# Transformer block: RWKV mixing, latent attention and gated feed-forward with Strassen products

A Trainium2 kernel in Tile, and a series of changes to it. Each change is traced through the code, then its result is given.

The kernel runs RWKV heads and latent attention as generator jobs that share the PE, sends their outputs through DRAM tiles, and then runs a gated feed-forward with two layer norms. Operands are split into high and low F32R parts, and `strassen` builds the up projection and most of the down projection from seven products of half-size blocks, while `plain` does the last part directly. NT-wide SBUF tiles of the feed-forward come from the tag `fs` with `N_F` slots, narrow temporaries from `ev` with 8, and PSUM results from 8 banks. The framework records every read and write of a tile and generates the semaphores. A slot passes on once all accesses to its tile are done, and in the tail `manual_schedule` fixes the order of PE and VectorE as written.

## The inputs

The reference program's inputs, by name, type and shape:

~~~text
x_prompt: float32 [1, 128, 2048]
x_sample: float32 [1, 512, 2048]
cache_ckv: float32 [1, 1, 128, 256]
cache_krope: float32 [1, 1, 128, 64]
state_wkv_fwd: float32 [1, 1, 16, 64, 64]
state_wkv_bwd: float32 [1, 1, 16, 64, 64]
c: float32 [1, 2048]
c_ctx: float32 [2048]
w_mod: float32 [1, 2048, 12288]
b_mod: float32 [1, 12288]
w_in: float32 [1, 2048, 4160]
q_norm_g: float32 [1, 512]
kv_norm_g: float32 [1, 256]
w_uq: float32 [1, 512, 1536]
w_uk: float32 [1, 256, 1024]
w_uv: float32 [1, 256, 1024]
tok_shift_mu: float32 [1, 3328]
w0_fwd: float32 [1, 1024]
w_up_fwd: float32 [1, 64, 1024]
a0_fwd: float32 [1, 1024]
a_up_fwd: float32 [1, 64, 1024]
w0_bwd: float32 [1, 1024]
w_up_bwd: float32 [1, 64, 1024]
a0_bwd: float32 [1, 1024]
a_up_bwd: float32 [1, 64, 1024]
g_up: float32 [1, 128, 1024]
k_k: float32 [1, 1024]
k_a: float32 [1, 1024]
r_k: float32 [1, 1024]
gn_g: float32 [1, 1024]
gn_b: float32 [1, 1024]
w_out: float32 [1, 2048, 2048]
ln1_g: float32 [1, 2048]
ln1_b: float32 [1, 2048]
w_ffn_gate: float32 [1, 2048, 5632]
w_ffn_up: float32 [1, 2048, 5632]
w_ffn_down: float32 [1, 5632, 2048]
ln2_g: float32 [1, 2048]
ln2_b: float32 [1, 2048]
~~~

## The kernel

This version passes the check below. Parts that the changes do not touch are left out, as marked.

~~~python
import math
from contextlib import ExitStack
import concourse.bass as bass
import concourse.tile as tile
from concourse import mybir
from concourse._compat import with_exitstack
F32 = mybir.dt.float32
F32R = mybir.dt.float32r
AF = mybir.ActivationFunctionType
ALU = mybir.AluOpType
AX = mybir.AxisListType
PSUM = bass.MemoryType.PSUM
P = 128
NS = 512
NP = 128
NT = NS + NP
HN = NT // 2
NK = NT + NP
HK = NK // 2
D = 2048
KT = D // P
FF = 5632
NFF = FF // P
NPAIR = 8
C = 64
NCH = NT // C
NWIN = 33
ALPHA = 2.0 ** 0.25
LN_EPS = 1e-5
RMS_EPS = 1e-6
GN_EPS = 64e-5
EXPH = math.exp(-0.5)
VEC = {}
# ... lines 34 to 38 left out
NV = _off
CST = {}
# ... lines 41 to 45 left out
NC_ = _off
N_S = 12
N_E = 3
N_W = 6
N_RAW = 3
GROUPS = ((0, 2), (2, 2), (4, 4), (8, 4), (12, 4))
N_PART = 3
TURN = 0.5
W_HOP = 2.4
M_HOP = 4.9
FIRST = (8.0, 7.0, 6.0)
RANK_R = 0
RANK_S = 1
RANK_W = 2
RANK_A = 3
RANK_Q = 3
RANK_M = 4
HOPS = ({"load": 3.73, "pow": 3.84, "kk": 1.18, "dec": 1.25, "prep": 1.68, "vr": 2.17, "tv": 0.36, "bk": 0.36, "gram": 1.35,
# ... lines 64 to 68 left out
         "bon0": 0.94, "bon": 0.36, "cen0": 0.0, "cen": 0.51, "ysq": 0.71, "pow2": 3.84, "gup0": 0.0, "gup": 0.36,
         "rms": 2.33, "krs": 7.15, "rope": 0.6, "sc": 0.0, "turn": 0.0, "val": 0.0})
N_WS = 2
ATT_POS = 23
N_A = 18
N_K = 12
N_F = 63
N_Q = 4
N_R = 10
NORM0 = "V"
NORM1 = "V"
N_PRE = 6
DONE0 = 0
E_OFF = 1
SP_END = 12
DONE1 = 0
LAST = 6
N_BOTH = 3
NORM3 = "V"
class Tensor:
    def __init__(self, eng):
        self.eng, self.now = eng, 0.0
    def matmul(self, out, lhsT, rhs, start, stop, share=1.0):
        n = 1
        for s in rhs.shape[1:]:
            n *= s
        k, m = lhsT.shape[0], lhsT.shape[-1]
        if rhs.dtype == F32R and n >= 256:
            t = n
        else:
            t = 4 * max(n, 16) * (0.25 if m <= 32 and n > 64 else 0.7 if m <= 32 else 0.8 if m <= 64 else 1.0)
        self.now += share * t / 2400.0
        self.eng.matmul(out, lhsT, rhs, start=start, stop=stop)
    def transpose(self, out, x, ident):
        self.now += 0.11
        self.eng.transpose(out, x, ident)
class Job:
    def __init__(self, gen, rank):
        self.gen, self.rank, self.ready, self.done, self.result = gen, rank, 0.0, False, None
class Jobs:
    def __init__(self, pe):
        self.pe, self.live = pe, []
    def spawn(self, gen, rank):
        job = Job(gen, rank)
        job.ready = self.pe.now
        self.live.append(job)
        return job
    def step(self):
# ... lines 117 to 126 left out
        except StopIteration as e:
            job.done, job.result = True, e.value
            self.live.remove(job)
    def run(self, until=None):
        while self.live and not (until and until.done):
            self.step()
@with_exitstack
def step_kernel(ctx: ExitStack, tc: tile.TileContext, a: dict, o: dict, upto: int = 99, npairs: int = NPAIR, dbg=None):
    nc = tc.nc
    HOP = dict(HOPS[0])
    V, A, G, DMA = nc.vector, nc.scalar, nc.gpsimd, nc.sync
    T = Tensor(nc.tensor)
    cp = ctx.enter_context(tc.tile_pool(name="cp", bufs=1))
    sctx = ExitStack()
    sp = sctx.enter_context(tc.tile_pool(name="sp", bufs=1))
    acc_ps = sctx.enter_context(tc.tile_pool(name="accps", bufs=2, space=PSUM))
    m_ps = sctx.enter_context(tc.tile_pool(name="mps", bufs=3, space=PSUM))
    dram = ctx.enter_context(tc.tile_pool(name="dram", bufs=1, space=bass.MemoryType.DRAM))
    uid = [0]
    def nm(s):
        uid[0] += 1
        return f"{s}_{uid[0]}"
    def tile_(name, n, tag, bufs, dtype=F32):
        return sp.tile([P, n], dtype, tag=tag, name=nm(name), bufs=bufs)
    rctx = ExitStack()
    rp = rctx.enter_context(tc.tile_pool(name="rp", bufs=1))
    def rtile(name, n, tag, bufs, dtype=F32):
        return rp.tile([P, n], dtype, tag=tag, name=nm(name), bufs=bufs)
    def slot(name, dtype=F32):
        return rtile(name, NT, "s", N_S, dtype)
    def edge(name):
        return tile_(name, 644, "e", N_E)
    def half5(name):
        return rtile(name, 512, "h5", 4)
    def small(name, n=16):
        return tile_(name, n, "sm", 16)
    def acc():
        return acc_ps.tile([P, 2, 512], F32, tag="acc", name=nm("acc"))
    def mps():
        return m_ps.tile([P, 512], F32, tag="m", name=nm("m"))
    def xps():
        return m_ps.tile([P, 512], F32, tag="x", name=nm("x"), bufs=1)
    vec = cp.tile([P, NV], F32, name="vec")
    DMA.dma_start(out=vec, in_=a["vecs"])
    cst = sp.tile([P, CST["rot"][0]], F32, name="cst")
    DMA.dma_start(out=cst, in_=a["consts"][:, :CST["rot"][0]])
    def vcol(name, i=0, n=1):
        return vec[:, VEC[name][0] + i: VEC[name][0] + i + n]
    def con(name):
        return cst[:, CST[name][0]: CST[name][0] + CST[name][1]]
    ident = con("ident")
    mhalf = cp.tile([P, 16], F32, name="mhalf")
    G.memset(mhalf, -0.5)
    def tt(eng, out, x, y, op):
        eng.tensor_tensor(out=out, in0=x, in1=y, op=op)
    def ts(eng, out, x, s1, s2=None, op0=ALU.mult, op1=ALU.add):
        if s2 is None:
            eng.tensor_scalar(out=out, in0=x, scalar1=s1, scalar2=None, op0=op0)
        else:
            eng.tensor_scalar(out=out, in0=x, scalar1=s1, scalar2=s2, op0=op0, op1=op1)
    def stt(out, x, s, y, op0, op1):
        V.scalar_tensor_tensor(out=out, in0=x, scalar=s, in1=y, op0=op0, op1=op1)
    def act(out, x, f, bias=0.0, scale=1.0):
        A.activation(out, x, f, bias=bias, scale=scale)
    def derived(name, src, n, s1, s2):
        t = cp.tile([P, n], F32, name=name)
        ts(V, t, src, s1, s2)
        return t
# ... lines 195 to 200 left out
    def load_raw(src):
        raw = tile_("raw", 512, "raw", N_RAW)[:, :src.shape[-1]]
        DMA.dma_start(out=raw, in_=src)
        return raw
# ... lines 205 to 211 left out
    def split_x(x, mk, n=NT):
        hi, lo = mk("xh", F32R), mk("xl", F32R)
        A.copy(hi[:, :n], x)
        tt(V, lo[:, :n], x, hi[:, :n].bitcast(F32), ALU.subtract)
        return hi, lo
    def mm3(ps, w, cols, x, first, last):
        (wh, wl), (xh, xl) = w, x
        for i, (ww, xx) in enumerate(((wh, xh), (wh, xl), (wl, xh))):
# ... lines 220 to 223 left out
    def granule(ps, w, g, xs):
        for k in range(4):
            kt = g * 4 + k
            yield from mm3(ps, w, k * P, xs[kt], kt == 0, kt == len(xs) - 1)
    class Weights:
        def __init__(self, srcs):
            self.srcs = iter(srcs)
            self.raw, self.ahead = None, None
            self.get()
            self.get()
# ... lines 234 to 238 left out
    def big(ps, ws, xs):
        for g in range(len(xs) // 4):
            yield from granule(ps, ws.get(), g, xs)
    def tiles(srcs, n, g0=0):
        return (src[g0 + g] for src in srcs for g in range(n))
    def run(gen):
        for _ in gen:
            pass
    def pv(ps):
        return ps[:, :, :HN]
    def sv(s):
        return s[:, :NT].rearrange("p (h n) -> p h n", h=2)
    mod = cp.tile([P, 96, 2], F32, name="mod")
    rms_s = cp.tile([P, 10], F32, name="rms_s")
# ... lines 253 to 263 left out
    def wmod_ahead(n):
        for k in range(0, KT, 4):
            raw = hp.tile([P, 2048], F32, tag="wm4", name=nm("wm4"), bufs=1).rearrange("p (k c) -> p k c", k=4)
# ... lines 267 to 297 left out
    def mcol(kind, kt, cond):
        return mod[:, kind * 16 + kt, cond: cond + 1]
    def modulate(x, h, mk, ks, kc, kt):
        ts(V, h[:, :NS], x[:, :NS], mcol(kc, kt, 0), mcol(ks, kt, 0))
        ts(V, h[:, NS:NT], x[:, NS:NT], mcol(kc, kt, 1), mcol(ks, kt, 1))
        return split_x(h[:, :NT], mk)
    hctx = ExitStack()
    hp = hctx.enter_context(tc.tile_pool(name="hp", bufs=1))
    ct = hp.tile([P, KT, 2], F32, name="ct")
    DMA.dma_start(out=ct, in_=a["cT"])
    cs = hp.tile([P, 2 * KT + 30], F32, name="cs")
    G.memset(cs, 0.0)
    ctt = hp.tile([P, KT, 2], F32, name="ctt")
# ... lines 311 to 313 left out
    def hslot(name, dtype=F32):
        return hp.tile([P, NT], dtype, tag="hs", name=nm(name), bufs=32)
    rkv_d = [[dram.tile([P, NT], F32, name=f"rkv{i}{j}") for j in range(3)] for i in range(npairs)]
    att_d = [dram.tile([P, NT], F32, name=f"att{j}") for j in range(7)]
    mix_d = [dram.tile([P, NT], F32, name=f"mix{j}") for j in range(16)]
    def long(name):
        return rtile(name, 2 * NT, "w", N_W)
# ... lines 321 to 334 left out
    xw, xa, xl = (rp.tile([P, NT], F32R, name=n) for n in ("xw", "xa", "xl"))
    sg_d = dram.tile([P, NT], F32, name="sg_d")
# ... lines 337 to 352 left out
    def shifted(f, p0, p1, mk=edge):
        i, j = divmod(f - 2, 3)
        for cols, t in token_shift(p0, p1, f, mk):
            DMA.dma_start(out=rkv_d[i][j][:, cols], in_=t)
        done["pair"] = (f - 1) // 3
# ... lines 358 to 434 left out
    def rows(h):
        return slice(64 * h, 64 * h + 64)
    def ch(t):
        return t.rearrange("p (c t) -> p c t", t=C)
    def cc(e):
        return slice(e * C, e * C + C)
    def hrow(h):
        return rows(1 - h)
    def wide(name):
        return rtile(name, 2 * NT, "w", N_W).rearrange("p (c b t) -> p c b t", b=2, t=C)
    def h10(t):
        return t.rearrange("p (c t) -> p c t", t=32)
    nd_bufs = [rp.tile([P, 512], F32, name=f"nd{i}") for i in range(1)]
    u_bufs = [rp.tile([P, NT], F32, name=f"uf{i}") for i in range(1)]
# ... lines 449 to 529 left out
    SPL = ((0, 384), (384, 256))
    def stat_cols(sq, rhs, n, bank=mps):
        ps = bank()
        for c in range(5):
            T.matmul(ps[:, c * n: c * n + n], sq[:, c * P: c * P + P], rhs, start=True, stop=True)
        return ps
    def spread(st, n, ps2=None):
        outs = []
        w_ = P // n
        for q, (c0, w) in enumerate(SPL):
            ps = mps() if ps2 is None else ps2[:, q, :]
            for j in range(w // P):
                c = c0 // P + j
                for e in range(n):
                    lhs = st[:, c * n + e: c * n + e + 1].broadcast_to([P, w_])
                    T.matmul(ps[w_ * e: w_ * e + w_, j * P: j * P + P], lhs, ident, start=True, stop=True)
            outs.append(ps)
        return outs
    def rpow(src, n, eps, scale, floor=False):
        st = small("st")
        if floor:
# ... lines 551 to 556 left out
    SEG = (slice(0, 384), slice(384, NT))
    CHS = (slice(0, 6), slice(6, NCH))
    def turn(v, s, j):
        return v if s == j else v[..., ::-1]
# ... lines 561 to 691 left out
    EG = ((0, 4), (4, 4), (8, 2))
# ... lines 693 to 700 left out
        def lanes(e):
            return [q + e for q in first] + ([(4, 0)[j] + e] if e < 2 else [])
        def both(t, h, e):
            return t[rows(h), first[0] + e: first[1] + e + 1: gap, h, :]
        def lane2(t, h):
            return t[rows(h), :2 * C].rearrange("p (d v) -> p d v", v=C)
# ... lines 707 to 780 left out
    HV = [slice(0, HN), slice(HN, NT)]
# ... lines 782 to 819 left out
    def rwkv():
        def start(i):
# ... lines 822 to 825 left out
            return sh, u
        def beside_first(i, sh, last):
            if last:
                yield from rwkv_post(*last)
            return sh, (yield from rwkv_decays(i, 1, sh))
        def beside_second(i, sh):
            yield from rwkv_bonus(i, sh)
            if i + 1 < npairs:
                return (yield from start(i + 1))
# ... lines 835 to 850 left out
    def wmods(first):
        yield first
        for n in range(8, 24):
            yield from wmod_chunk(n, wmod_ahead(n))
# ... lines 855 to 858 left out
    if upto >= 3:
        wm = jobs.spawn(wmods(mods), RANK_W)
    jobs.run(mg)
    if upto >= 3:
        for job in (wm, *stats):
            jobs.run(job)
    hctx.close()
    if upto < 3:
        jobs.run()
        order.close()
        if dbg and "rw" in dbg:
            t = edge("dbg")
            DMA.dma_start(out=t[:, :NT], in_=mix_d[8])
            DMA.dma_start(out=dbg["rw"], in_=t[:, :NT])
        rctx.close()
        return
    HOP.update(HOPS[1])
    SCALE = 1.0 / math.sqrt(192.0)
    actx = ExitStack()
    ap_ = actx.enter_context(tc.tile_pool(name="ap", bufs=1, reuse_waits="tile"))
    def aslot(name, dtype=F32):
        return ap_.tile([P, NT], dtype, tag="as", name=nm(name), bufs=N_A)
    def kslot(name, dtype=F32):
        return ap_.tile([P, NK], dtype, tag="ak", name=nm(name), bufs=N_K)
    def rms(j0, n, gname, mk):
        raw = []
        for j in range(n):
            t = mk("araw")
            DMA.dma_start(out=t[:, :NT], in_=att_d[j0 + j])
            raw.append(t)
        yield HOP["rms"]
        pss = spread(rms_s[:, 0:5] if j0 == 0 else rms_s[:, 5:10], 1, acc())
        for j in range(n):
            for (c0, w), ps in zip(SPL, pss):
                stt(raw[j][:, c0: c0 + w], raw[j][:, c0: c0 + w], vcol(gname, j), ps[:, :w], ALU.mult, ALU.mult)
        return raw
    def attention():
        qn = [split_x(t, aslot) for t in (yield from rms(0, 4, "qg", aslot))]
        ckv = yield from rms(4, 2, "kvg", kslot)
        cks = []
        for j in range(2):
            c = ckv[j]
            A.copy(c[:, NT:NK], c[:, NS:NT])
# ... lines 902 to 904 left out
            A.copy(hi, c)
            tt(V, lo, c, hi.bitcast(F32), ALU.subtract)
            cks.append((hi, lo))
        del ckv, c
        cosn, sinn = edge("cos"), edge("sin")
        DMA.dma_start(out=cosn[:, :NS], in_=a["rope"][0])
        DMA.dma_start(out=sinn[:, :NS], in_=a["rope"][1])
        rot = ap_.tile([P, P], F32, name="rot")
# ... lines 913 to 1005 left out
        heads = {}
        def prepare(hd):
            if hd % 2 == 0:
                qx = yield from rope_part()
                vs = yield from values_of_pair()
            else:
                qx, vs = (heads[hd - 1][n] for n in ("qx", "vs"))
            q = yield from nope_part()
            k = yield from keys()
            yield HOP["sc"]
            heads[hd] = dict(q=q, qx=qx, k=k, vs=vs, vS=vs[hd % 2], out=aslot("att"))
        def product(ps, hd, qs, ks):
            hh = heads[hd]
            (qh, ql), (kh, kl), qx = hh["q"], hh["k"], hh["qx"][hd % 2]
            for l, r, n in ((qh[:, qs], kh[:, ks], 0), (qh[:, qs], kl[:, ks], 1), (ql[:, qs], kh[:, ks], 2),
                            (qx[:, qs], krh[:, ks], 3), (qx[:, qs], krl[hd % 2][:, ks], 4)):
                T.matmul(ps, l, r, start=n == 0, stop=n == 4)
        def scores(hd, qb):
            ps = acc()
            for hf in range(2):
                product(ps[:, hf, :HN], hd, slice(qb * P, qb * P + P), slice(hf * HN, hf * HN + HN))
                yield 0.0
            p = aslot("P")
            rc = softmax(pv(ps), sv(p))
            ts(G, p, p, rc, 0.0)
            return p
        def prompt_scores(hd):
# ... lines 1033 to 1036 left out
            p = hh["pp"] = ap_.tile([P, 2 * P], F32, tag="pp", name=nm("pp"), bufs=1)
            rc = softmax(ps[:, :P].unsqueeze(1), p[:, :P].unsqueeze(1))
            ts(G, p[:, :P], p[:, :P], rc, 0.0)
        def prompt_turn(hd):
            p = heads[hd]["pp"]
            ps = mps()
            T.transpose(ps[:, :P], p[:, :P], ident)
            A.copy(p[:, P:2 * P], ps[:, :P])
        def prompt_values(hd):
            hh = heads[hd]
            ps = mps()
# ... lines 1048 to 1058 left out
        def values(hd, qb, pt):
            hh = heads[hd]
            qs = slice(qb * P, qb * P + P)
            if qb == 0:
                hh["po"] = xps()
            for c in range(5):
                T.matmul(hh["po"][:, qs], hh["vS"][:, c * P: c * P + P], pt[:, c * P: c * P + P], start=c == 0, stop=c == 4)
            if qb == 3:
                A.copy(hh["out"][:, :NS], hh["po"])
                DMA.dma_start(out=mix_d[hd], in_=hh["out"])
        yield from prepare(0)
        ps_ = [(yield from scores(0, 0)), (yield from scores(0, 1))]
        for n in range(32):
            hd, qb = divmod(n, 4)
            yield 3.0 if n + 2 >= 32 else HOP["turn"]
            pt = turned(ps_.pop(0))
            yield 0.0
            if qb == 1 and hd < 7:
                yield from prepare(hd + 1)
            if n + 2 < 32:
                ps_.append((yield from scores(*divmod(n + 2, 4))))
            if qb < 3:
                (prompt_scores, prompt_turn, prompt_values)[qb](hd)
            yield 1.5 if n + 2 >= 32 else HOP["val"]
            values(hd, qb, pt)
            yield 0.0
    jobs.spawn(attention(), RANK_A)
# ... lines 1086 to 1097 left out
    fp = ctx.enter_context(tc.tile_pool(name="fp", bufs=1, reuse_waits="tile"))
    b_ps = ctx.enter_context(tc.tile_pool(name="bps", bufs=8, space=PSUM, reuse_waits="tile"))
    def ftile(name, n, tag, bufs, dtype=F32):
        return fp.tile([P, n], dtype, tag=tag, name=nm(name), bufs=bufs)
    def fslot(name, dtype=F32):
        return ftile(name, NT, "fs", N_F, dtype)
    def tmp(name, dtype=F32):
        return ftile(name, HN, "ev", 8, dtype)
    def bank():
        return b_ps.tile([P, 512], F32, tag="b", name=nm("b"))
    idn = fp.tile([P, P], F32, name="idn")
    DMA.dma_start(out=idn, in_=a["consts"][:, CST["ident"][0]: CST["ident"][0] + P])
    one = fp.tile([P, P], F32, name="one")
    G.memset(one, 1.0)
    H1, H2 = slice(0, HN), slice(HN, NT)
    def split_to(x, hi, lo):
        A.copy(hi, x)
        tt(V, lo, x, hi.bitcast(F32), ALU.subtract)
    def operands(n, first, eng=V, early=None):
        out = [None] * n
        def second(b1, b2, e=None):
            if e:
                p1, h2_, l2_ = e
                tt(V, b1[:, H1], b1[:, H2], b1[:, H1], ALU.subtract)
                split_to(b2[:, H2], h2_[:, H2], l2_[:, H2])
            else:
                p1, h2_, l2_ = fslot("p1", F32R), fslot("p2", F32R), fslot("p2", F32R)
                split_to(b1[:, H1], p1[:, H1], p1[:, H2])
                tt(G, b1[:, H1], b1[:, H2], b1[:, H1], ALU.subtract)
                split_to(b2, h2_, l2_)
            tt(V, b1[:, H2], b2[:, H2], b1[:, H2], ALU.subtract)
            return b1, b2, p1, h2_, l2_
        def third(b1, b2, p1, h2_, l2_):
            ht, lt, hu, lu = fslot("t1", F32R), fslot("t1", F32R), fslot("t2", F32R), fslot("t2", F32R)
            split_to(b1, ht, lt)
            tt(eng, b2[:, H2], b2[:, H2], b1[:, H1], ALU.subtract)
            tt(eng, b2[:, H1], b2[:, H1], b2[:, H2], ALU.subtract)
            split_to(b2, hu, lu)
            return {1: (p1[:, H1], p1[:, H2]), 2: (h2_[:, H1], l2_[:, H1]), 3: (h2_[:, H2], l2_[:, H2]),
                    5: (ht[:, H1], lt[:, H1]), 7: (ht[:, H2], lt[:, H2]), 6: (hu[:, H2], lu[:, H2]), 4: (hu[:, H1], lu[:, H1])}
        for t in range(n + 2):
            if t < n:
                out[t] = first(t)
            if 0 <= t - 1 < n:
                out[t - 1] = second(*out[t - 1], *([early[t - 1]] if early else []))
            if 0 <= t - 2 < n:
                out[t - 2] = third(*out[t - 2])
        return out
    ORDER = (1, 7, 5, 6, 4, 2, 3)
    class Quads:
        def __init__(self, gen):
            self.gen = gen(self)
            self.buf, self.beside, self.first = [], None, []
            for _ in range(N_Q - 1):
                self.push()
# ... lines 1153 to 1158 left out
        def get(self):
            self.push()
            return self.buf.pop(0)
# ... lines 1162 to 1166 left out
        def split(self, r):
# ... lines 1168 to 1170 left out
            return hi, lo
        def plain(self, srcs):
            raw, self.first = self.first, []
            for src in srcs:
                raw.append(self.load(src))
                if len(raw) > 4:
                    yield self.split(raw.pop(0))
            for r in raw:
                yield self.split(r)
        def units(self, pairs, begun, follow):
            nxt = None
            for n, src in enumerate(pairs):
                ng = src.shape[1]
                gs = range(ng)
                q = nxt or {}
                nxt = {}
                for k in (0, 2, 3, 1):
                    for g in gs:
                        if (k, g) not in q:
                            q[k, g] = self.load(src[k, g])
                def ahead(k):
                    if n + 1 < len(pairs):
                        for g in range(pairs[n + 1].shape[1]):
                            nxt[k, g] = self.load(pairs[n + 1][k, g])
                    elif follow:
                        self.first.append(self.load(follow.pop(0)))
                for g in gs:
                    if n >= begun:
                        yield self.split(q[0, g])
                for g in gs:
                    s3 = ftile("raw", 512, "raw", N_R)[:, :src.shape[-1]]
                    tt(G, s3, q[0, g], q[2, g], ALU.subtract)
                    yield self.split(s3)
                for g in gs:
                    tt(V, q[2, g], q[2, g], q[3, g], ALU.add)
                    yield self.split(q[2, g])
                for g in gs:
                    tt(V, q[0, g], q[2, g], q[0, g], ALU.subtract)
                    del q[2, g]
                    yield self.split(q[0, g])
                ahead(2)
                for g in gs:
                    yield self.split(q.pop((3, g)))
                ahead(3)
                for g in gs:
                    if n >= begun:
                        yield self.split(q[1, g])
                    tt(G, q[1, g], q[1, g], q.pop((0, g)), ALU.subtract)
                ahead(0)
                for g in gs:
                    yield self.split(q.pop((1, g)))
                ahead(1)
    def product(qs, ops, ng, m):
        npr = len(ops) // ng
        ps = bank()[:, :HN]
# ... lines 1226 to 1233 left out
        return ps
    def begin(qs, ops, ng, out, u1):
        A.copy(u1, product(qs, ops, ng, 1))
        out(0, 0, product(qs, ops, ng, 2), u1)
    def strassen(qs, ops, ng, out, u1=None, beside=None):
        bk = {}
        for m in [m for m in ORDER if m > 2 or u1 is None]:
            ps = bk[m] = product(qs, ops, ng, m)
            if m == 1:
                u1 = tmp("u1")
                A.copy(u1, ps)
            elif m == 6:
                u2, u3 = tmp("u2"), tmp("u3")
                tt(V, u2, ps, u1, ALU.add)
                tt(V, u3, bk[7], u2, ALU.add)
                out(1, 1, bk[5], u3)
                tt(V, u2, bk[5], u2, ALU.add)
            elif m in (2, 3, 4):
                out(*{2: (0, 0, ps, u1), 4: (1, 0, ps, u3), 3: (0, 1, ps, u2)}[m])
            if beside:
                next(beside, None)
    def plain(qs, ops, ng, halves, out, beside=()):
        npr = len(ops) // ng
        for m in range(2):
            ps = [bank()[:, :HN] for _ in halves]
            for q in range(2):
                for g in range(ng):
                    wh, wl = qs.get()
                    for k in range(npr):
                        cs_ = slice(k * P, k * P + P)
                        for t, n in zip(ps, halves):
                            xh, xl_ = ops.plain(g * npr + k, q, n)
                            for i, (w, x) in enumerate(((wh, xh), (wh, xl_), (wl, xh))):
                                T.matmul(t, w[:, cs_], x, start=q + g + k + i == 0,
                                         stop=q == 1 and i == 2 and k == npr - 1 and g == ng - 1)
                    if beside:
                        next(beside, None)
            for t, n in zip(ps, halves):
                out(m, n, t, None)
    def gated(kind, f, zz):
        def out(m, n, ps, u):
            c = u if ps is None else ps if u is None else tmp("c")
            if c is not ps and c is not u:
                tt(V, c, ps, u, ALU.add)
            for o_, w, cnd in ((0, 192, 0), (192, 128, 1)) if n else ((0, HN, 0),):
                z = zz[m][:, n * HN + o_: n * HN + o_ + w]
                stt(z, c[:, o_: o_ + w], mcol(kind, f + m, cnd), z, ALU.mult, ALU.add)
        return out
    class Norm:
        def __init__(self, c0=0, w=NT, p=P, rooms=None):
            self.cols, self.w, self.p, self.c = slice(c0, c0 + w), w, p, None
            self.rooms = rooms
        def temp(self, name):
            return (fslot if self.w > HN else tmp)(name)
        def add(self, z, later=None, eng=G):
            z = z[:, self.cols]
            if self.c is None:
                self.c, self.s1, self.s2 = (r[:, self.cols] for r in self.rooms or [fslot(n_) for n_ in ("nc", "ns1", "ns2")])
                for c in range(0, self.w, HN):
                    ps = bank()
                    T.matmul(ps[:, :HN], one, z[:, c: c + HN], start=True, stop=True)
                    act(self.c[:, c: c + HN], ps[:, :HN], AF.Copy, scale=1.0 / P)
                tt(V, self.s1, z, self.c, ALU.subtract)
                act(self.s2, self.s1, AF.Square)
            else:
                d, q = self.temp("nd"), self.temp("nq")
                tt(V, d, z, self.c, ALU.subtract)
                act(q, d, AF.Square)
                tt(eng, self.s1, self.s1, d, ALU.add)
                if later is None:
                    tt(V, self.s2, self.s2, q, ALU.add)
                else:
                    later.append(lambda: tt(V, self.s2, self.s2, q, ALU.add))
        def total(self):
            ps = bank()[:, :self.w]
            T.matmul(ps, one, self.s1, start=True, stop=True)
            return ps
        def sums(self, total=None):
            p = self.p
            out = bank(), bank()
            for ps, sq in zip(out, (self.s1, self.s2)):
                for c in range(5):
                    T.matmul(ps[:p, c: c + 1], sq[:, c * p: c * p + p], one[:, 0:1], start=True, stop=True)
            ps = self.total() if total is None else total
            self.mean = self.s1
            stt(self.mean, ps, -1.0 / D, self.c, ALU.mult, ALU.subtract)
            return out
        def stats(self, a1, a2, eps):
            p = self.p
            m1, m2, v, rs = (ftile(n_, 8, "st", 8)[:p, :5] for n_ in ("m1", "m2", "v", "rs"))
            ts(V, m1, a1[:p, :5], -1.0 / D, 0.0)
            tt(V, m2, m1, m1, ALU.mult)
            stt(v, a2[:p, :5], 1.0 / D, m2, ALU.mult, ALU.subtract)
            ts(V, v, v, 1.0, eps)
            tt(G, rs, v, mhalf[:p, :5], ALU.pow)
            return rs
        def spread(self, rs):
            p, self.rstd = self.p, self.s2
            ps = bank()
            for q in range(5):
                T.matmul(ps[:, q * p: q * p + p], rs[:, q: q + 1].broadcast_to([p, P]), idn[:p, :p], start=True, stop=True)
            A.copy(self.rstd, ps[:, :self.w])
        def done(self, eps):
            self.spread(self.stats(*self.sums(), eps))
        def apply(self, z, how):
            z = z[:, self.cols]
            if how != "T":
                tt(G if how == "G" else V, z, z, self.mean, ALU.add)
                tt(V, z, z, self.rstd, ALU.mult)
                return
            for c in range(0, self.w, HN):
                hs = slice(c, c + HN)
                ps = bank()[:, :HN]
                T.matmul(ps, idn, z[:, hs], start=True, stop=False)
                T.matmul(ps, one[0:1, :], self.mean[0:1, hs], start=False, stop=True)
                tt(V, z[:, hs], ps, self.rstd[:, hs], ALU.mult)
    NF2 = NFF // 2
    h_d = [[dram.tile([P, NT], F32, name=f"hd{j}{n}") for n in range(7)] for j in range(NF2)]
    z_d = [[dram.tile([P, NT], F32, name=f"zd{c}{j}") for j in range(16)] for c in range(5)]
# ... lines 1353 to 1355 left out
    w_pairs += [a["w_down4"][j][:, c: c + 1] for c in range(4) for j in range(8)]
    w_pairs += [a["w_down"][j] for j in range(8)]
    def sequence(q):
        def granules():
            for n in range(2):
                for f in range(KT):
                    for g in range(4):
                        for j in range(4) if n + f == 0 else ():
                            if j == 1:
                                yield a["w_out"][f][g]
                            mixed(4 * g + j, 0)
                        if n + f:
                            yield a["w_out"][f][g]
            for w in w_pairs[:N_PRE]:
                for k in range(2):
                    for g in range(2):
                        yield w[k, g]
        yield from q.plain(granules())
        last = [w[k, g] for w in w_pairs[-8:] + w_pairs[N_BOTH - 8:] for k in range(4) for g in range(2)]
        yield from q.units(w_pairs[:-8], N_PRE, last)
        yield from q.plain(last)
    def loaded(src, name):
        t = fslot(name)
        DMA.dma_start(out=t, in_=src)
        return t
    hg, hb = ftile("hg", 32, "hg", 1).rearrange("p (f c) -> p f c", c=2), ftile("hb", 32, "hb", 1).rearrange("p (f c) -> p f c", c=2)
    for c in range(2):
        sc, sh = mod[:, 64:80, c], mod[:, 48:64, c]
        tt(V, hg[:, :, c], sc, vcol("ln1g", 0, 16), ALU.mult)
        tt(V, hb[:, :, c], sc, vcol("ln1b", 0, 16), ALU.mult)
        tt(V, hb[:, :, c], hb[:, :, c], sh, ALU.add)
    def hidden(f, n):
        z = z1[f]
        norms[n].apply(z, (NORM0, NORM1)[n][f % len((NORM0, NORM1)[n])])
        hs = (H1, H2)[n]
        DMA.dma_start(out=z_d[0][f][:, hs], in_=z[:, hs])
        if dbg and "x2" in dbg:
# ... lines 1393 to 1452 left out
    ms.clear()
    def hidden1(i):
        for f in (2 * i, 2 * i + 1):
            hidden(f, 1)
# ... lines 1457 to 1460 left out
        def out(m, n, ps, u):
            t = s[m][:, n * HN: n * HN + HN]
            tt(V, t, ps, u, ALU.add)
            act(t, t, AF.Silu)
        return out
    def up(s):
        def out(m, n, ps, u):
            t, c = s[m][:, n * HN: n * HN + HN], tmp("c")
            tt(V, c, ps, u, ALU.add)
            tt(G, t, t, c, ALU.mult)
        return out
    def stored(i, b1, b2):
        def put(n, x, hi, lo):
            split_to(x, hi, lo)
            for q, t in enumerate((hi, lo)):
                DMA.dma_start(out=h_d[i][n + q], in_=t.bitcast(F32))
# ... lines 1477 to 1496 left out
    class Fetch:
        def __init__(self, k0, n):
            self.k0, self.t, self.room, self.count = k0, [[None] * 7 for _ in range(n)], 0, 0
            self.every, self.turn = 2, 0
            kinds = ((0, 1), (2, 3)) if k0 == NF2 - LAST else ((0,), (1, 2), (3, 4), (5, 6))
            self.order = [(i, m) for q in kinds for i in range(n) for m in q]
        def __len__(self):
            return len(self.t)
# ... lines 1505 to 1509 left out
        def step(self):
            self.turn += 1
            if self.turn % self.every == 0 and self.count < min(self.room, len(self.order)):
                self.fetch()
        def operand(self, i, m):
# ... lines 1515 to 1518 left out
            return (t[0][:, H1], t[0][:, H2]) if q == 0 else (t[q][:, hs], t[q + 1][:, hs])
        def plain(self, i, q, n):
            t = self.t[i]
            while t[2 * q + 1] is None:
                self.fetch()
            return tuple(x[:, (H1, H2)[n]] for x in t[2 * q: 2 * q + 2])
        def released(self, n):
            self.every = 1
            for m in ORDER:
                self.room += n * {1: 1, 5: 2, 4: 2, 3: 2}.get(m, 0)
                yield
    begun, beside = [], None
    ops = [{1: (e[0][:, H1], e[0][:, H2]), 2: (e[1][:, H1], e[2][:, H1])} for e in early]
    for w in range(N_PRE):
        if w % 2 == 0:
            s, u1 = [fslot("s"), fslot("s")], fslot("u1")
            begun.append((s, u1))
        begin(qs, ops, 2, (gate, up)[w % 2](s), u1[:, (H1, H2)[w % 2]])
        if w == DONE1:
            norms[1].done(LN_EPS / ALPHA ** 2)
    ops = operands(8, hidden1, V, early)
    del early
    if upto < 5:
        return
    loads = ExitStack()
    fetch = Fetch(0, 4)
    for j in range(NF2):
        if j == NF2 - 1:
            loads.enter_context(tc.manual_schedule(engines={mybir.EngineType.SP}))
        s, u1 = begun.pop(0) if begun else ([fslot("s"), fslot("s")], None)
        for w, out in enumerate((gate(s), up(s))):
            if w and j == NF2 - 1:
                qs.beside, beside = fetch, fetch.released(8)
            strassen(qs, ops, 2, out, None if u1 is None else u1[:, (H1, H2)[w]], beside=beside)
            if w == 0:
                for _ in beside or ():
                    pass
                beside = None
        beside = stored(j, *s)
        del s, u1
    del ops
    rooms = [fslot(n_) for n_ in ("nc", "ns1", "ns2")]
    norms = [Norm(n * HN, HN, 64, rooms) for n in range(2)]
    def finish(f, n):
        z, hs = z1[f], (H1, H2)[n]
        norms[n].apply(z, NORM3)
        act(z[:, hs], z[:, hs], AF.Identity, bias=vcol("ln2b", f), scale=vcol("ln2g", f))
        DMA.dma_start(out=o["yT"][f][:, hs], in_=z[:, hs])
    z1 = []
    k0 = 0
    sizes = (4, 1), (4, 1), (4, 1), (4, 1), (6, 2)
    ahead, behind, last = {}, [], beside
    def sums_ahead(c, j):
        z = ahead[c, j] = [loaded(z_d[c][f], "z") for f in (2 * j, 2 * j + 1)]
        if c == 0:
            for f, t in zip((2 * j, 2 * j + 1), z):
                act(t, t, AF.Identity, bias=vcol("ln1b", f), scale=vcol("ln1g", f))
    def sums_behind():
        while behind:
            c, f, t = behind.pop(0)
            DMA.dma_start(out=z_d[c + 1][f], in_=t)
    def moved(c, j, n):
        rel = fetch.released(n) if fetch and j == 7 else None
        for k in range(len(ORDER)):
            if k == 4:
# ... lines 1584 to 1592 left out
    for c, (npr, ng) in enumerate(sizes):
# ... lines 1594 to 1597 left out
        for j in range(8):
# ... lines 1599 to 1602 left out
            strassen(qs, ops, ng, gated(5, 2 * j, z), beside=beside)
            for _ in beside:
                pass
            behind += [(c, 2 * j + m, z[m]) for m in range(2)]
            del z
        del ops
    def summed(n, j):
        if j:
            for z in z1[2 * j - 2 * (j == 1): 2 * j + 2]:
                norms[n].add(z)
    for j in range(8):
        if j == 1:
            loads.close()
        z = ahead.pop((4, j))
        if j == 0:
            sums_behind()
        if j < 7:
            sums_ahead(4, j + 1)
        plain(qs, ops, ng, (1, 0) if j < N_BOTH else (1,), gated(5, 2 * j, z))
        z1 += z
        del z
        summed(1, j)
        if j < N_BOTH:
            summed(0, j)
    order = ExitStack()
    order.enter_context(tc.manual_schedule(engines={mybir.EngineType.PE, mybir.EngineType.DVE}))
    def second_half():
        for k in range(36):
            if k == 4:
                sums = norms[1].sums()
            elif k == 6:
                rs = norms[1].stats(*sums, LN_EPS / ALPHA ** 2)
            elif k == 11:
                norms[1].spread(rs)
            elif k > 11 and k % 3 != 2:
                finish((k - 12) // 3 * 2 + k % 3, 1)
            while later:
                later.pop(0)()
            yield
    later = []
    beside = second_half()
    for j in range(N_BOTH, 8):
        plain(qs, ops, ng, (0,), gated(5, 2 * j, z1[2 * j: 2 * j + 2]), beside)
        for z in z1[2 * j: 2 * j + 2]:
            norms[0].add(z, later, V if j == 7 else G)
    run(beside)
    while later:
        later.pop(0)()
    del ops
    last = norms[0]
    rs = last.stats(*last.sums(last.total()), LN_EPS / ALPHA ** 2)
    centred = []
    for f in range(KT):
        z = z1[f][:, H1]
        if f % 3 < 2:
            tt(V, z, z, last.mean, ALU.add)
            centred.append(z)
            continue
        ps = bank()[:, :HN]
        T.matmul(ps, idn, z, start=True, stop=False)
        T.matmul(ps, one[0:1, :], last.mean[0:1, :], start=False, stop=True)
        centred.append(ps)
        if f == 2:
            last.spread(rs)
    for f in range(KT):
        z = z1[f][:, H1]
        tt(V, z, centred[f], last.rstd, ALU.mult)
        if f % 4 == 2:
            ts(V, z, z, vcol("ln2g", f), vcol("ln2b", f))
        else:
            act(z, z, AF.Identity, bias=vcol("ln2b", f), scale=vcol("ln2g", f))
        DMA.dma_start(out=o["yT"][f][:, H1], in_=z)
    order.close()
def _constants():
    import numpy as np
    c = np.zeros((P, NC_), np.float32)
    def put(name, m):
        c[:, CST[name][0]: CST[name][0] + CST[name][1]] = m
    put("ident", np.eye(P))
    s = np.arange(P)[:, None] % C
    t = np.arange(C)[None, :]
    put("gmask", np.concatenate([s < t, s <= t], 1))
    t32, s32 = (np.arange(P) % 32)[:, None], np.arange(32)[None, :]
    put("lmask", (t32 >= 16) & (s32 < 16))
    put("par", np.stack([np.arange(P) % 2 == 0, np.arange(P) % 2 == 1], 1))
    hd = np.arange(P) // 64
    blk = (hd[:, None] == hd[None, :]).astype(np.float32)
    put("blk", blk)
    put("cen", np.eye(P) - blk / 64)
    put("blk2", np.stack([hd == 0, hd == 1], 1))
    sel = np.zeros((P, 2))
    for g in range(4):
        sel[32 * g, 0] = sel[32 * g + 1, 1] = 1
    put("sel", sel)
    put("ones", 1.0)
    rot = np.zeros((P, P))
    for h in (0, 64):
        for e in range(32):
            rot[h + 32 + e, h + e] = -1.0
            rot[h + e, h + 32 + e] = 1.0
    put("rot", rot)
    put("rst", (np.arange(384) % C != 0)[None, :])
    freqs = np.float32(10000.0) ** (-np.arange(16, dtype=np.float32) / np.float32(16))
    n = np.arange(NS)
    ang = np.concatenate([(n // 64).astype(np.float32)[:, None] * freqs, (n % 64).astype(np.float32)[:, None] * freqs], -1)
    cos = np.tile(np.cos(ang.astype(np.float64)).T, (4, 1))
    sin = np.tile(np.sin(ang.astype(np.float64)).T, (4, 1))
    return c, np.stack([cos, sin]).astype(np.float32)
def _layout(x):
# ... lines 1712 to 1719 left out
    def ftiles(w):
        k, f = w.shape
        return ca(w.reshape(k // 512, 4, P, f // P, P).transpose(3, 0, 2, 1, 4).reshape(f // P, k // 512, P, 512))
# ... lines 1723 to 1730 left out
    out["w_in"] = ftiles(np.concatenate(rw_order(rw) + [q, kv, kr, kr], 1))
    def cols(v):
        return v.reshape(-1, P).T
    vecs = {
# ... lines 1735 to 1755 left out
    def quads(w, n):
        k, f = w.shape
        w = w.reshape(k // (2 * n * P), n, 2, P, f // (2 * P), 2, P)
        return ca(w.transpose(4, 5, 2, 0, 3, 1, 6).reshape(f // (2 * P), 4, k // (2 * n * P), P, n * P))
# ... lines 1760 to 1767 left out
_OUTS = {"yT": (KT, P, NT), "ckv": (2, P, P), "krope": (64, P), "states": (NPAIR, P, 2, C)}
def kernel(**inputs):
# ... lines 1770 to 1774 left out
    for name, v in _layout(inputs).items():
        arrays[f"in_{name}_dram"] = v
        a[name] = nc.dram_tensor(f"in_{name}_dram", v.shape, F32, kind="ExternalInput").ap()
    for name, shape in _OUTS.items():
        o[name] = nc.dram_tensor(f"out_{name}_dram", shape, F32, kind="ExternalOutput").ap()
# ... lines 1780 to 1789 left out
~~~

## The check

Each version is built for the chip and then run in the instruction-level simulator with its race detector on. The run must end, and the outputs must be finite and agree with the reference within bounds. A version can fail by a data race (a PSUM bank conflict among them), a semaphore race, a deadlock, NaN or inf, wrong values, a read of memory that it has not written, or a refusal by the build. The simulator fills memory that was never written with NaN and refuses most reads of bytes that still belong to an earlier tile. Tile gives a tile its slot at its first write; tiles of one tag take their slots in the order in which the code first writes them, while other ready work may be reordered; a deadlock over slots is found when the kernel is built.

## Change 1, to the kernel above

~~~diff
--- before.py
+++ after.py
@@ -75,16 +75,16 @@
 N_F = 63
 N_Q = 4
 N_R = 10
-NORM0 = "V"
-NORM1 = "V"
+NORM0 = "GV"
+NORM1 = "GV"
 N_PRE = 6
 DONE0 = 0
 E_OFF = 1
 SP_END = 12
 DONE1 = 0
 LAST = 6
-N_BOTH = 3
-NORM3 = "V"
+NORM2 = "GTGV"
+NORM3 = "G"
 class Tensor:
     def __init__(self, eng):
         self.eng, self.now = eng, 0.0
@@ -1118,14 +1118,14 @@
         def second(b1, b2, e=None):
             if e:
                 p1, h2_, l2_ = e
-                tt(V, b1[:, H1], b1[:, H2], b1[:, H1], ALU.subtract)
+                tt(G, b1[:, H1], b1[:, H2], b1[:, H1], ALU.subtract)
                 split_to(b2[:, H2], h2_[:, H2], l2_[:, H2])
             else:
                 p1, h2_, l2_ = fslot("p1", F32R), fslot("p2", F32R), fslot("p2", F32R)
                 split_to(b1[:, H1], p1[:, H1], p1[:, H2])
                 tt(G, b1[:, H1], b1[:, H2], b1[:, H1], ALU.subtract)
                 split_to(b2, h2_, l2_)
-            tt(V, b1[:, H2], b2[:, H2], b1[:, H2], ALU.subtract)
+            tt(G, b1[:, H2], b2[:, H2], b1[:, H2], ALU.subtract)
             return b1, b2, p1, h2_, l2_
         def third(b1, b2, p1, h2_, l2_):
             ht, lt, hu, lu = fslot("t1", F32R), fslot("t1", F32R), fslot("t2", F32R), fslot("t2", F32R)
@@ -1252,7 +1252,7 @@
                 out(*{2: (0, 0, ps, u1), 4: (1, 0, ps, u3), 3: (0, 1, ps, u2)}[m])
             if beside:
                 next(beside, None)
-    def plain(qs, ops, ng, halves, out, beside=()):
+    def plain(qs, ops, ng, halves, out):
         npr = len(ops) // ng
         for m in range(2):
             ps = [bank()[:, :HN] for _ in halves]
@@ -1326,13 +1326,21 @@
             stt(v, a2[:p, :5], 1.0 / D, m2, ALU.mult, ALU.subtract)
             ts(V, v, v, 1.0, eps)
             tt(G, rs, v, mhalf[:p, :5], ALU.pow)
-            return rs
-        def spread(self, rs):
-            p, self.rstd = self.p, self.s2
-            ps = bank()
-            for q in range(5):
-                T.matmul(ps[:, q * p: q * p + p], rs[:, q: q + 1].broadcast_to([p, P]), idn[:p, :p], start=True, stop=True)
-            A.copy(self.rstd, ps[:, :self.w])
+            return m1, rs
+        def spread(self, sts):
+            p = self.p
+            self.mean, self.rstd = self.s1, self.s2
+            for st, out in zip(sts, (self.mean, self.rstd)):
+                for q0, q1 in ((0, 3), (3, 5)) if self.w > HN else ((0, 5),):
+                    ps = bank()
+                    for q in range(q0, q1):
+                        T.matmul(ps[:, (q - q0) * p: (q - q0) * p + p], st[:, q: q + 1].broadcast_to([p, P]), idn[:p, :p],
+                                 start=True, stop=True)
+                    cols = slice(q0 * p, q1 * p)
+                    if out is self.mean:
+                        tt(V, out[:, cols], ps[:, :(q1 - q0) * p], self.c[:, cols], ALU.subtract)
+                    else:
+                        A.copy(out[:, cols], ps[:, :(q1 - q0) * p])
         def done(self, eps):
             self.spread(self.stats(*self.sums(), eps))
         def apply(self, z, how):
@@ -1371,7 +1379,7 @@
                     for g in range(2):
                         yield w[k, g]
         yield from q.plain(granules())
-        last = [w[k, g] for w in w_pairs[-8:] + w_pairs[N_BOTH - 8:] for k in range(4) for g in range(2)]
+        last = [w[k, g] for w in w_pairs[-8:] + w_pairs[-4:] for k in range(4) for g in range(2)]
         yield from q.units(w_pairs[:-8], N_PRE, last)
         yield from q.plain(last)
     def loaded(src, name):
@@ -1536,7 +1544,7 @@
         begin(qs, ops, 2, (gate, up)[w % 2](s), u1[:, (H1, H2)[w % 2]])
         if w == DONE1:
             norms[1].done(LN_EPS / ALPHA ** 2)
-    ops = operands(8, hidden1, V, early)
+    ops = operands(8, hidden1, G, early)
     del early
     if upto < 5:
         return
@@ -1561,7 +1569,7 @@
     norms = [Norm(n * HN, HN, 64, rooms) for n in range(2)]
     def finish(f, n):
         z, hs = z1[f], (H1, H2)[n]
-        norms[n].apply(z, NORM3)
+        norms[n].apply(z, (NORM2, NORM3)[n][f % len((NORM2, NORM3)[n])])
         act(z[:, hs], z[:, hs], AF.Identity, bias=vcol("ln2b", f), scale=vcol("ln2g", f))
         DMA.dma_start(out=o["yT"][f][:, hs], in_=z[:, hs])
     z1 = []
@@ -1618,61 +1626,29 @@
             sums_behind()
         if j < 7:
             sums_ahead(4, j + 1)
-        plain(qs, ops, ng, (1, 0) if j < N_BOTH else (1,), gated(5, 2 * j, z))
+        plain(qs, ops, ng, (1, 0) if j < 4 else (1,), gated(5, 2 * j, z))
         z1 += z
         del z
         summed(1, j)
-        if j < N_BOTH:
+        if j < 4:
             summed(0, j)
     order = ExitStack()
-    order.enter_context(tc.manual_schedule(engines={mybir.EngineType.PE, mybir.EngineType.DVE}))
-    def second_half():
-        for k in range(36):
-            if k == 4:
-                sums = norms[1].sums()
-            elif k == 6:
-                rs = norms[1].stats(*sums, LN_EPS / ALPHA ** 2)
-            elif k == 11:
-                norms[1].spread(rs)
-            elif k > 11 and k % 3 != 2:
-                finish((k - 12) // 3 * 2 + k % 3, 1)
-            while later:
-                later.pop(0)()
-            yield
-    later = []
-    beside = second_half()
-    for j in range(N_BOTH, 8):
-        plain(qs, ops, ng, (0,), gated(5, 2 * j, z1[2 * j: 2 * j + 2]), beside)
+    order.enter_context(tc.manual_schedule(engines={mybir.EngineType.PE}))
+    for j in range(4, 8):
+        plain(qs, ops, ng, (0,), gated(5, 2 * j, z1[2 * j: 2 * j + 2]))
         for z in z1[2 * j: 2 * j + 2]:
-            norms[0].add(z, later, V if j == 7 else G)
-    run(beside)
-    while later:
-        later.pop(0)()
+            norms[0].add(z)
+        if j == 4:
+            sums = norms[1].sums()
+        elif j == 5:
+            norms[1].spread(norms[1].stats(*sums, LN_EPS / ALPHA ** 2))
+            for f in range(KT):
+                finish(f, 1)
+    order.close()
     del ops
-    last = norms[0]
-    rs = last.stats(*last.sums(last.total()), LN_EPS / ALPHA ** 2)
-    centred = []
+    norms[0].done(LN_EPS / ALPHA ** 2)
     for f in range(KT):
-        z = z1[f][:, H1]
-        if f % 3 < 2:
-            tt(V, z, z, last.mean, ALU.add)
-            centred.append(z)
-            continue
-        ps = bank()[:, :HN]
-        T.matmul(ps, idn, z, start=True, stop=False)
-        T.matmul(ps, one[0:1, :], last.mean[0:1, :], start=False, stop=True)
-        centred.append(ps)
-        if f == 2:
-            last.spread(rs)
-    for f in range(KT):
-        z = z1[f][:, H1]
-        tt(V, z, centred[f], last.rstd, ALU.mult)
-        if f % 4 == 2:
-            ts(V, z, z, vcol("ln2g", f), vcol("ln2b", f))
-        else:
-            act(z, z, AF.Identity, bias=vcol("ln2b", f), scale=vcol("ln2g", f))
-        DMA.dma_start(out=o["yT"][f][:, H1], in_=z)
-    order.close()
+        finish(f, 0)
 def _constants():
     import numpy as np
     c = np.zeros((P, NC_), np.float32)
~~~

The change drops the interleaved tail for a plainer one, rebuilds the mean in `spread`, moves several operations to GpSimd, and removes `beside` from `plain`'s parameters but not its body. Two things are to be checked: whether `beside` inside `plain` resolves at every call to something `next` accepts without unwanted work, and whether `s1` holds the negated mean when `apply` reads it, though both `sums` and `spread` write it.

`plain` is nested in `step_kernel`, so without the parameter its `if beside:` reads the enclosing name. The down projection hands that name to `strassen(qs, ops, ng, gated(5, 2 * j, z), beside=beside)` and then runs `for _ in beside:` to the end. The lines after it, `del z`, `del ops`, `summed` and the two `plain` loops, leave the name as it is. A finished generator is truthy and `next(beside, None)` returns `None`, so all 12 calls of `plain` resolve it and do no extra work.

`sums` issues ten column matmuls and the one of `total` before its `stt` writes `s1`, so the banks hold raw sums. `stats` turns the first into `m1` = -sum/`D`. `spread` lays 5 × 64 values of `m1` along 320 columns and writes bank minus `c`. It does not read `s1`, so this write repeats -sum/`D` - `c` and does not stack on the first. `spread` comes before the `finish(f, 1)` calls at `j == 5`, and inside `done` before the `finish(f, 0)` calls, so `apply` reads the negated mean.

Verdict: it passes the check.

Result: the version passed the check.

## Change 2, to the kernel above

~~~diff
--- before.py
+++ after.py
@@ -72,7 +72,7 @@
 ATT_POS = 23
 N_A = 18
 N_K = 12
-N_F = 63
+N_F = 62
 N_Q = 4
 N_R = 10
 NORM0 = "V"
@@ -875,6 +875,7 @@
     HOP.update(HOPS[1])
     SCALE = 1.0 / math.sqrt(192.0)
     actx = ExitStack()
+    early_p = ctx.enter_context(tc.tile_pool(name="ep", bufs=1, side="right"))
     ap_ = actx.enter_context(tc.tile_pool(name="ap", bufs=1, reuse_waits="tile"))
     def aslot(name, dtype=F32):
         return ap_.tile([P, NT], dtype, tag="as", name=nm(name), bufs=N_A)
@@ -892,6 +893,7 @@
             for (c0, w), ps in zip(SPL, pss):
                 stt(raw[j][:, c0: c0 + w], raw[j][:, c0: c0 + w], vcol(gname, j), ps[:, :w], ALU.mult, ALU.mult)
         return raw
+    begun = []
     def attention():
         qn = [split_x(t, aslot) for t in (yield from rms(0, 4, "qg", aslot))]
         ckv = yield from rms(4, 2, "kvg", kslot)
@@ -1065,7 +1067,8 @@
                 T.matmul(hh["po"][:, qs], hh["vS"][:, c * P: c * P + P], pt[:, c * P: c * P + P], start=c == 0, stop=c == 4)
             if qb == 3:
                 A.copy(hh["out"][:, :NS], hh["po"])
-                DMA.dma_start(out=mix_d[hd], in_=hh["out"])
+                (DMA if hd < 7 else G).dma_start(out=mix_d[hd], in_=hh["out"])
+        begun_raw = []
         yield from prepare(0)
         ps_ = [(yield from scores(0, 0)), (yield from scores(0, 1))]
         for n in range(32):
~~~

The change lowers `N_F` from 63 to 62, opens a right-side pool `early_p`, adds two empty lists, and issues the last head's store to `mix_d` from GpSimd. Two things are to be checked: whether the `fs` tiles live at once, from `begun` through the first `strassen` calls, fit 62 slots, and whether the store of `mix_d[7]` lands before that tensor is read and its source slot reused.

Each of the eight `early` entries brings three NT-wide tiles, `p1, h2_, l2_ = e`, the ones the other branch takes from `fslot`. `third` adds four, `ht, lt, hu, lu`. `begin` writes only `s[0]` and `u1`, so its six calls leave 3 + 3 tiles in `begun`. At the last `third`, seven pairs hold 49, the last entry 3, `begun` 6, and `b1`, `b2` 2: 60. `ht` and `lt` make 62. The subtraction into `b2[:, H2]` is the last read of `b1`; its slot goes to `hu`, and 62 are held again.

`split_to(b2, hu, lu)` must now write `lu`, the 63rd. `b2` is freed only after the subtraction that writes `lu`. Operand tiles serve all 22 rounds, and `s[0]` and `u1` wait for the `m == 6` product, which reads `lu` of all eight pairs. No slot can come free, so the circle is closed.

The store of `mix_d[7]` is a plain copy that GpSimd may issue, and its accesses to `hh["out"]` and `mix_d[7]` are recorded, so readers wait for it.

Verdict: it deadlocks.

Result: the version deadlocked.

~~~text
DeadlockException: Deadlock detected!
Tile t2_3443_21117 (needed by I-21123, InstTensorTensor from kernel.py::181) is waiting for a slot of tag 'fs' of pool 'fp' (bufs=62); all of that tag's slots are held by p1_3071_19152, p1_3104_19331, p1_3137_19510, p1_3170_19689, p1_3203_19868, p1_3236_20047, p1_3269_20226, p1_3302_20405, p2_3072_19153, p2_3073_19154, p2_3105_19332, p2_3106_19333, p2_3138_19511, p2_3139_19512, p2_3171_19690, p2_3172_19691, p2_3204_19869, p2_3205_19870, p2_3237_20048, p2_3238_20049, p2_3270_20227, p2_3271_20228, p2_3303_20406, p2_3304_20407, s_3305_20420, s_3345_20609, s_3377_20767, t1_3412_20970, t1_3413_2097 [cut]
[cut]
~~~

## Change 3, to the kernel above

~~~diff
--- before.py
+++ after.py
@@ -72,7 +72,7 @@
 ATT_POS = 23
 N_A = 18
 N_K = 12
-N_F = 63
+N_F = 62
 N_Q = 4
 N_R = 10
 NORM0 = "V"
~~~

The change lowers `N_F`, the number of slots behind the tag `fs`, from 63 to 62. Two things are to be checked: whether the tiles of `operands`, `begun` and the `s` pair first written in `strassen` fit 62 slots together, and whether the tiles of `Fetch`, `rooms`, `ahead` and `z1` in the down projection can each obtain a slot in the written order.

One operand set is seven tiles: `p1`, `h2_`, `l2_` from an `early` entry, and `ht`, `lt`, `hu`, `lu` from `third`. In `begun`, `gate` and `up` have touched only `s[0]`, so three rounds hold three `s[0]` and three `u1`. As `third` starts on the eighth pair, 7 × 7 + 3 + 6 = 58 slots are taken, and `b1` and `b2` make 60. `ht` and `lt` bring 62. `tt(eng, b2[:, H2], b2[:, H2], b1[:, H1], ALU.subtract)` ends the use of `b1`, and `hu` takes that slot.

`lu` then needs a slot while 62 of 62 are held. `b2` stays until the subtraction that writes `lu` has read it. The 55 operand tiles stay through the `NF2` = 22 rounds. The six of `begun` stay until `strassen` has its `m == 6` product, which takes `lu` as input. Each holder waits for `lu`, and `lu` waits for a holder.

The `fs` tiles of `Fetch`, `rooms`, `ahead` and the second `z1` are first written later in the code. One tag is served in written order, so they stand behind `lu`.

Verdict: it deadlocks.

Result: the version deadlocked.

~~~text
DeadlockException: Deadlock detected!
Tile t2_3443_21114 (needed by I-21120, InstTensorTensor from kernel.py::181) is waiting for a slot of tag 'fs' of pool 'fp' (bufs=62); all of that tag's slots are held by p1_3071_19149, p1_3104_19328, p1_3137_19507, p1_3170_19686, p1_3203_19865, p1_3236_20044, p1_3269_20223, p1_3302_20402, p2_3072_19150, p2_3073_19151, p2_3105_19329, p2_3106_19330, p2_3138_19508, p2_3139_19509, p2_3171_19687, p2_3172_19688, p2_3204_19866, p2_3205_19867, p2_3237_20045, p2_3238_20046, p2_3270_20224, p2_3271_20225, p2_3303_20403, p2_3304_20404, s_3305_20417, s_3345_20606, s_3377_20764, t1_3412_20967, t1_3413_2096 [cut]
[cut]
~~~

## Change 4, on top of change 1

~~~diff
--- before.py
+++ after.py
@@ -875,6 +875,7 @@
     HOP.update(HOPS[1])
     SCALE = 1.0 / math.sqrt(192.0)
     actx = ExitStack()
+    early_p = ctx.enter_context(tc.tile_pool(name="ep", bufs=1, side="right"))
     ap_ = actx.enter_context(tc.tile_pool(name="ap", bufs=1, reuse_waits="tile"))
     def aslot(name, dtype=F32):
         return ap_.tile([P, NT], dtype, tag="as", name=nm(name), bufs=N_A)
@@ -892,6 +893,7 @@
             for (c0, w), ps in zip(SPL, pss):
                 stt(raw[j][:, c0: c0 + w], raw[j][:, c0: c0 + w], vcol(gname, j), ps[:, :w], ALU.mult, ALU.mult)
         return raw
+    begun = []
     def attention():
         qn = [split_x(t, aslot) for t in (yield from rms(0, 4, "qg", aslot))]
         ckv = yield from rms(4, 2, "kvg", kslot)
@@ -1065,7 +1067,8 @@
                 T.matmul(hh["po"][:, qs], hh["vS"][:, c * P: c * P + P], pt[:, c * P: c * P + P], start=c == 0, stop=c == 4)
             if qb == 3:
                 A.copy(hh["out"][:, :NS], hh["po"])
-                DMA.dma_start(out=mix_d[hd], in_=hh["out"])
+                (DMA if hd < 7 else G).dma_start(out=mix_d[hd], in_=hh["out"])
+        begun_raw = []
         yield from prepare(0)
         ps_ = [(yield from scores(0, 0)), (yield from scores(0, 1))]
         for n in range(32):
@@ -1266,8 +1269,6 @@
                             for i, (w, x) in enumerate(((wh, xh), (wh, xl_), (wl, xh))):
                                 T.matmul(t, w[:, cs_], x, start=q + g + k + i == 0,
                                          stop=q == 1 and i == 2 and k == npr - 1 and g == ng - 1)
-                    if beside:
-                        next(beside, None)
             for t, n in zip(ps, halves):
                 out(m, n, t, None)
     def gated(kind, f, zz):
@@ -1285,7 +1286,7 @@
             self.rooms = rooms
         def temp(self, name):
             return (fslot if self.w > HN else tmp)(name)
-        def add(self, z, later=None, eng=G):
+        def add(self, z):
             z = z[:, self.cols]
             if self.c is None:
                 self.c, self.s1, self.s2 = (r[:, self.cols] for r in self.rooms or [fslot(n_) for n_ in ("nc", "ns1", "ns2")])
@@ -1299,24 +1300,14 @@
                 d, q = self.temp("nd"), self.temp("nq")
                 tt(V, d, z, self.c, ALU.subtract)
                 act(q, d, AF.Square)
-                tt(eng, self.s1, self.s1, d, ALU.add)
-                if later is None:
-                    tt(V, self.s2, self.s2, q, ALU.add)
-                else:
-                    later.append(lambda: tt(V, self.s2, self.s2, q, ALU.add))
-        def total(self):
-            ps = bank()[:, :self.w]
-            T.matmul(ps, one, self.s1, start=True, stop=True)
-            return ps
-        def sums(self, total=None):
+                tt(G, self.s1, self.s1, d, ALU.add)
+                tt(V, self.s2, self.s2, q, ALU.add)
+        def sums(self):
             p = self.p
             out = bank(), bank()
             for ps, sq in zip(out, (self.s1, self.s2)):
                 for c in range(5):
                     T.matmul(ps[:p, c: c + 1], sq[:, c * p: c * p + p], one[:, 0:1], start=True, stop=True)
-            ps = self.total() if total is None else total
-            self.mean = self.s1
-            stt(self.mean, ps, -1.0 / D, self.c, ALU.mult, ALU.subtract)
             return out
         def stats(self, a1, a2, eps):
             p = self.p
~~~

The change strips `beside` from `plain`'s body and the total and early mean from `Norm`, opens a pool `early_p`, adds two empty lists, and issues the last head's store from GpSimd. Two things are to be checked: whether `spread` alone leaves the negated mean in `s1` before any `apply` reads it, and whether the store of `mix_d[7]` is ordered before its reader and the reuse of `hh["out"]`.

`sums` issues five matmuls on `s1` and five on `s2` and writes neither. `stats` makes `m1` = -sum/`D` from the first bank. `spread` binds `self.mean` to `s1` and writes the spread `m1` minus `c`; `c` is what `add` took off every tile, so this is the negated mean. The write needs `m1`, and `m1` needs the matmuls, so `s1` is read before it is replaced. The five `start=True` matmuls of a bank hit separate columns, and the Trainium skill ("PSUM — Partial Sum Buffer") states that a start clears bits, not data. `rstd` is also bound only in `spread`, which stands before both sets of sixteen `finish` calls, and `norms[1].done` at `w == DONE1` calls it before `hidden1` runs.

`hd < 7 else G` moves one store, that of `hd` 7. `A.copy` writes `hh["out"]`; the store reads it and writes `mix_d[7]`, a tile of the pool `dram`. Both accesses are recorded, so a reader of `mix_d[7]` and the next owner of the `as` slot wait for the store's completion, whichever queue issues it. `early_p` is a new name whose diff takes no tile from it.

Verdict: it passes the check.

Result: the version passed the check.

## Change 5, on top of change 4

~~~diff
--- before.py
+++ after.py
@@ -875,7 +875,6 @@
     HOP.update(HOPS[1])
     SCALE = 1.0 / math.sqrt(192.0)
     actx = ExitStack()
-    early_p = ctx.enter_context(tc.tile_pool(name="ep", bufs=1, side="right"))
     ap_ = actx.enter_context(tc.tile_pool(name="ap", bufs=1, reuse_waits="tile"))
     def aslot(name, dtype=F32):
         return ap_.tile([P, NT], dtype, tag="as", name=nm(name), bufs=N_A)
@@ -893,7 +892,6 @@
             for (c0, w), ps in zip(SPL, pss):
                 stt(raw[j][:, c0: c0 + w], raw[j][:, c0: c0 + w], vcol(gname, j), ps[:, :w], ALU.mult, ALU.mult)
         return raw
-    begun = []
     def attention():
         qn = [split_x(t, aslot) for t in (yield from rms(0, 4, "qg", aslot))]
         ckv = yield from rms(4, 2, "kvg", kslot)
@@ -1067,8 +1065,7 @@
                 T.matmul(hh["po"][:, qs], hh["vS"][:, c * P: c * P + P], pt[:, c * P: c * P + P], start=c == 0, stop=c == 4)
             if qb == 3:
                 A.copy(hh["out"][:, :NS], hh["po"])
-                (DMA if hd < 7 else G).dma_start(out=mix_d[hd], in_=hh["out"])
-        begun_raw = []
+                DMA.dma_start(out=mix_d[hd], in_=hh["out"])
         yield from prepare(0)
         ps_ = [(yield from scores(0, 0)), (yield from scores(0, 1))]
         for n in range(32):
@@ -1121,14 +1118,14 @@
         def second(b1, b2, e=None):
             if e:
                 p1, h2_, l2_ = e
-                tt(G, b1[:, H1], b1[:, H2], b1[:, H1], ALU.subtract)
+                tt(V, b1[:, H1], b1[:, H2], b1[:, H1], ALU.subtract)
                 split_to(b2[:, H2], h2_[:, H2], l2_[:, H2])
             else:
                 p1, h2_, l2_ = fslot("p1", F32R), fslot("p2", F32R), fslot("p2", F32R)
                 split_to(b1[:, H1], p1[:, H1], p1[:, H2])
                 tt(G, b1[:, H1], b1[:, H2], b1[:, H1], ALU.subtract)
                 split_to(b2, h2_, l2_)
-            tt(G, b1[:, H2], b2[:, H2], b1[:, H2], ALU.subtract)
+            tt(V, b1[:, H2], b2[:, H2], b1[:, H2], ALU.subtract)
             return b1, b2, p1, h2_, l2_
         def third(b1, b2, p1, h2_, l2_):
             ht, lt, hu, lu = fslot("t1", F32R), fslot("t1", F32R), fslot("t2", F32R), fslot("t2", F32R)
@@ -1255,7 +1252,7 @@
                 out(*{2: (0, 0, ps, u1), 4: (1, 0, ps, u3), 3: (0, 1, ps, u2)}[m])
             if beside:
                 next(beside, None)
-    def plain(qs, ops, ng, halves, out):
+    def plain(qs, ops, ng, halves, out, beside=()):
         npr = len(ops) // ng
         for m in range(2):
             ps = [bank()[:, :HN] for _ in halves]
~~~

The change removes `early_p` and the two empty lists, stores every head from the sync queue, moves two subtractions in `second` to VectorE, and gives `plain` an unused `beside` parameter. Two things are to be checked: whether each half of `b1` and `b2` still has its needed value when `second` overwrites `b1` in place, and whether `plain` issues the same work with `beside` unread.

All eight pairs take the branch `if e:`, since `operands(8, hidden1, G, early)` passes `early`. The first subtraction reads both halves of `b1` and writes `b1[:, H1]`; the old first half is no longer needed, because operand 1 was kept in `p1` and used by `begin`. `split_to` only reads `b2`. The second subtraction reads `b2[:, H2]`, still unchanged, and the old `b1[:, H2]`, which the first one left intact. Each output has exactly the pattern of its own input, and `tensor_tensor` has no two-port mode, so an element is read before its place is written. The recorded dependencies order the pair on VectorE, and the reads and writes of `third` after them.

`plain` in the version it starts from has no `beside` left in its body, and its callers pass five arguments, so the default `()` is never looked at. Each call makes 2 × 2 × 2 = 8 `qs.get()` calls, and 12 calls make 96. `last` lists 12 pairs × 4 × 2 = 96 granules. The removed lists and pool held nothing, and the sync store keeps its recorded dependencies.

Verdict: it passes the check.

Result: the version passed the check.

## Change 6, on top of change 1

~~~diff
--- before.py
+++ after.py
@@ -1266,8 +1266,6 @@
                             for i, (w, x) in enumerate(((wh, xh), (wh, xl_), (wl, xh))):
                                 T.matmul(t, w[:, cs_], x, start=q + g + k + i == 0,
                                          stop=q == 1 and i == 2 and k == npr - 1 and g == ng - 1)
-                    if beside:
-                        next(beside, None)
             for t, n in zip(ps, halves):
                 out(m, n, t, None)
     def gated(kind, f, zz):
@@ -1314,9 +1312,6 @@
             for ps, sq in zip(out, (self.s1, self.s2)):
                 for c in range(5):
                     T.matmul(ps[:p, c: c + 1], sq[:, c * p: c * p + p], one[:, 0:1], start=True, stop=True)
-            ps = self.total() if total is None else total
-            self.mean = self.s1
-            stt(self.mean, ps, -1.0 / D, self.c, ALU.mult, ALU.subtract)
             return out
         def stats(self, a1, a2, eps):
             p = self.p
~~~

The change deletes the `next(beside, None)` step from `plain` and the total and early mean computation from `sums`. Two things are to be checked: whether `s1` receives the negated mean in `spread` after `sums` has read it and before `apply` uses it, and whether every generator bound to `beside` is run to its end without help from `plain`.

`sums` issues five matmuls on `s1` and five on `s2` and returns the two banks with both tiles untouched. `stats` scales the first to `m1` = -sum/`D`. `spread` binds `self.mean` to `s1` and writes the spread `m1` minus `c`, which is minus the mean. That write needs `m1`, and `m1` needs the matmuls, so `s1` is read first and replaced after. `spread` precedes `finish(f, 1)` at `j == 5`, and `norms[0].done` precedes `finish(f, 0)`.

A step in `plain` could advance only what the enclosing `beside` names when `plain` runs. In the up projection `for _ in beside or ():` drains the `stored` of the round before after `w == 0`, and that of the last round passes to `last`. `fetch.released(8)` yields seven times, and the seven products of the last `strassen` call `next` seven times, so every addition to `room` is made. In the down projection `for _ in beside:` finishes each generator right after its `strassen`. At the first `plain` call the name therefore holds a finished generator, and the deleted line got only `None` from it.

Verdict: it passes the check.

Result: the version passed the check.

## Change 7, to the kernel above

~~~diff
--- before.py
+++ after.py
@@ -1266,8 +1266,6 @@
                             for i, (w, x) in enumerate(((wh, xh), (wh, xl_), (wl, xh))):
                                 T.matmul(t, w[:, cs_], x, start=q + g + k + i == 0,
                                          stop=q == 1 and i == 2 and k == npr - 1 and g == ng - 1)
-                    if beside:
-                        next(beside, None)
             for t, n in zip(ps, halves):
                 out(m, n, t, None)
     def gated(kind, f, zz):
~~~

The change deletes the `next(beside, None)` step from `plain`, so `second_half` and the queued `later` additions run only after the last `plain` loop. Two things are to be checked: whether the `ev` tiles held by pending `later` entries leave slots for the writes ahead of them in the manual VectorE order, and whether `run(beside)` still issues every `finish(f, 1)` with valid statistics.

`add` takes `d, q = self.temp("nd"), self.temp("nq")`, both from `ev` with 8 slots. `d` is free after the Square and the addition into `s1`; `q` waits for the addition queued in `later`. The loop over `range(N_BOTH, 8)` makes 5 × 2 = 10 such calls, and without the step in `plain` the first `later.pop(0)()` comes in `run(beside)`, after all ten.

`j` = 3, 4, 5 and the first call of `j` = 6 leave 7 `q` tiles held. The eighth call puts `d` in the last slot, and `act(q, d, AF.Square)` needs a ninth. `d` cannot go before that Square. The seven queued additions are VectorE work, which `manual_schedule` keeps in written order; ahead of them stands the ninth call's `d`, and the tag serves that after the eighth `q`. The circle is closed.

`run(beside)` makes 36 steps: `sums` at 4, `stats` at 6, `spread` at 11, sixteen `finish` calls from 12 on, over complete sums of `norms[1]`. That place is in order but lies behind the stop.

Verdict: it deadlocks.

Result: the version deadlocked.

~~~text
DeadlockException: Deadlock detected!
Tile nq_7396_40587 (needed by I-40589, InstActivation from kernel.py::190) is waiting for a slot of tag 'ev' of pool 'fp' (bufs=8); all of that tag's slots are held by nd_7395_40586, nq_7304_40180, nq_7306_40185, nq_7334_40314, nq_7336_40319, nq_7364_40448, nq_7366_40453, nq_7394_40582.
If the tiles on a line above must be live at the same time, raise bufs= for their tag or give some of them another tag.
  line 1778, in kernel: with tile.TileContext(nc, schedule_with_timeline_sim=True) as tc:
~~~
